# A change to a kernel

A Trainium2 kernel in raw Bass. Each change is traced through the code before it is run; then its result is given, and at the end why.

## The inputs

From the reference program:

~~~python
D_MODEL = 1024
BATCH = 1
SEQ = 512
DEPTH = 2
GRID_W = 64
CTX_LEN = 256
N_MIXERS = 3
HEAD_DIM = 64
ROPE_BASE = 10000.0
ROPE_PAIRS_PER_AXIS = HEAD_DIM // 4
Q_BLOCK = 128
NORM_EPS = 1e-6
NEG_INF = -1e30
DIFF_HEADS = D_MODEL // (2 * HEAD_DIM)
NA_HEADS = D_MODEL // HEAD_DIM
NA_KH_MAX = 8
NA_KW = 16
SWA_HEADS = D_MODEL // HEAD_DIM
SWA_KV_HEADS = SWA_HEADS // 4
SWA_WINDOW = 128
D_FF = 2816
CONV_W = 3
N_LAYERS_A = (DEPTH + N_MIXERS - 1) // N_MIXERS
N_LAYERS_B = (DEPTH + N_MIXERS - 2) // N_MIXERS
N_LAYERS_C = (DEPTH + N_MIXERS - 3) // N_MIXERS
DEPTH_2 = 1
CHUNK = 64
F_TINY = 1e-30
DN_HEADS = 4
DN_DK = 128
DN_DV = 128
DN_QK = DN_HEADS * DN_DK
DN_V = DN_HEADS * DN_DV
CONV_K = 3
HG_HEADS = 4
HG_DK = 128
HG_DV = 128
HG_K = HG_HEADS * HG_DK
HG_V = HG_HEADS * HG_DV
N_GROUPS = 4
EXPERTS_PER_GROUP = 8
N_EXPERTS = N_GROUPS * EXPERTS_PER_GROUP
TOP_K_IN_GROUP = 2
D_EXPERT = D_MODEL // 2
MOE_BLOCK = 128
N_IN = sum(IN_SIZES)
F32 = jnp.float32
def setup_inputs(seed=0):
    out = dict(first_inputs(seed))
    for name, value in second_inputs(seed + 1).items():
        if name != "x":
            out[name + "_2"] = value
    return out
def setup_inputs(seed=0):
    import zlib
    import numpy as np
    out = dict(_drawn_inputs(seed))
    spreads = {}
    factors = {'ffn_conv_b': 2.927,
     'ctx_2': 6.583,
     'c_ctx_2': 8.0,
     'b_ada_2': 2.958,
     'g_mix_2': 7.435,
     'g_ffn_2': 4.584,
     'g_final_2': 7.38,
     'dn_norm_g_2': 8.0,
     'hg_norm_g_2': 8.0,
     'b_router_grp_2': 37.717,
     'b_router_exp_2': 43.872}
    for name, (base, spread) in spreads.items():
        noise = np.random.default_rng([zlib.crc32(name.encode()), seed]).standard_normal(out[name].shape)
        drawn = base * np.exp(spread * noise) if base else spread * noise
        out[name] = jnp.asarray(drawn.astype(out[name].dtype))
    for name, factor in factors.items():
        out[name] = (out[name] * factor).astype(out[name].dtype)
    return out
~~~

## The kernel

This version passes the check below. Parts that the changes do not touch are left out, as marked.

~~~python
from contextlib import ExitStack, contextmanager
import concourse.bass as bass
import numpy as np
from concourse import mybir
from concourse.alu_op_type import AluOpType as ALU
ACT = mybir.ActivationFunctionType
F32 = mybir.dt.float32
FR = mybir.dt.float32r
U32 = mybir.dt.uint32
I32 = mybir.dt.int32
AX_X = mybir.AxisListType.X
P = 128
D = 1024
KD = D // P
TX, TC = 512, 256
TT = TX + TC
NTX, NTC = TX // P, TC // P
NT = NTX + NTC
GRID_W = 64
# ... lines 20 to 22 left out
NF = FF // P
EPS = 1e-6
NEG = -1e30
LAM_INIT = 0.8 - 0.6 * float(np.exp(-0.3 * 0))
KW = 16
KH = 8
NSLOT = 14
# ... lines 30 to 39 left out
LEVELS = 7
# ... lines 41 to 44 left out
TOPK = 2
# ... lines 46 to 65 left out
ROWS = {}
_at = 0
for _n, _k in (("lam", 4 * HD), ("a_log", 8), ("dt_bias", 8), ("b_router", NG + NE)):
    ROWS[_n] = (_at, _k)
# ... lines 70 to 132 left out
    window = np.where(ok, 0.0, NEG)
# ... lines 134 to 144 left out
    def sem(self, name):
        self.n += 1
        self.fresh.append(self.nc.alloc_semaphore(f"{name}_{self.n}"))
        return self.fresh[-1]
    def sb(self, ctx, name, shape, dt=F32):
        self.n += 1
        t = ctx.enter_context(self.nc.sbuf_tensor(f"{name}_{self.n}", shape, dt))
        self.place[t.name] = self.nc.sbuf_base - 4 * int(np.prod(shape[1:]))
        return t
# ... lines 154 to 156 left out
    def ps(self, ctx, name, shape, dt=F32):
        self.n += 1
        return ctx.enter_context(self.nc.psum_tensor(f"{name}_{self.n}", shape, dt))
    def const(self, name):
        at, k = CONST[name]
        return self.consts[:, at:at + k]
# ... lines 163 to 170 left out
        mine, self.fresh = self.fresh, []
# ... lines 172 to 191 left out
        def _(sp):
            sp.dma_start(K.vecs[:], vecs).then_inc(loaded, 16)
            sp.wait_ge(loaded, 16)
        @block.scalar
        def _(act):
            act.wait_ge(loaded, 16)
            nc.scalar.activation(K.cond[:], K.vec("c", 0, 4 * KD), ACT.Silu).then_inc(siluc, 1)
            act.wait_ge(siluc, 1)
        @block.vector
        def _(dve):
            dve.wait_ge(loaded, 16)
            nc.vector.tensor_scalar(K.subln[:], K.vec("subln"), 1.0 - LAM_INIT, None, ALU.mult)
            dve.drain()
# ... lines 205 to 211 left out
    ident = K.const("ident")
# ... lines 213 to 217 left out
        both = K.sb(ctx, "ada_both", [P, KD, 4], FR)
        row = K.sb(ctx, "ada_row", [4, n_cols])
        acc = K.ps(ctx, "ada_acc", [P, U, 512])
        turned = K.ps(ctx, "ada_turned", [P, n_cols // P, 4])
# ... lines 222 to 224 left out
        block = ctx.enter_context(K.block())
        @block.sync
        def _(sp):
            with sp.Fori(0, n_groups // U) as it:
                for u in range(U):
                    sp.wait_ge(acc_full[u], it + 1)
                    sp.dma_start(wt[u][:], wv[:, :, at((it * U + u) * G, G)]).then_inc(w_full[u], 16)
# ... lines 232 to 296 left out
        self.K, self.ring, self.weights, self.segments = K, ring, weights, segments
        self.jobs = [(layer, s, b) for layer, s, blocks in segments for b in blocks]
        self.count = len(self.jobs)
# ... lines 300 to 331 left out
        self.done = min(self.done + n, self.count)
# ... lines 333 to 339 left out
def norm(K, src, dst, weight, scale_at, shift_at, mod=True):
# ... lines 341 to 349 left out
        sq, summed, inv, root, scaled, gained, done = (
            K.sem("norm_" + n) for n in ("sq", "summed", "inv", "root", "scaled", "gained", "done"))
        block = ctx.enter_context(K.block())
# ... lines 353 to 368 left out
        def _(pe):
            for c in range(KD):
                pe.wait_ge(sq, c + 1)
                for s, a, b in parts:
                    last = nc.tensor.matmul(ss[:, a:b], ones, squares[:, c, a:b], start=(c == 0), stop=(c == KD - 1))
            last.then_inc(summed, 1)
# ... lines 375 to 392 left out
    def __init__(self, K, ctx, weight, scale_at, shift_at, ctx_tokens, by_column=False):
        self.K, self.weight, self.scale_at, self.shift_at, self.by_column = K, weight, scale_at, shift_at, by_column
# ... lines 395 to 427 left out
        for s, _, _ in self.spans:
# ... lines 429 to 456 left out
def features(K, h, w, segments, tok, evac, first=None, aside=None):
# ... lines 458 to 470 left out
        block = ctx.enter_context(K.block())
# ... lines 472 to 544 left out
def token_rows(K, h, w, col0, n_cols, tiles, dst, aside=None, also=()):
# ... lines 546 to 557 left out
        block = ctx.enter_context(K.block())
# ... lines 559 to 621 left out
def rope(K, qk, n_chunks):
    nc = K.nc
    with ExitStack() as ctx:
        turned = [K.sb(ctx, f"turned{u}", [P, 1, TX]) for u in range(2)]
# ... lines 626 to 629 left out
        block = ctx.enter_context(K.block())
        @block.tensor
        def _(pe):
            with pe.Fori(0, n_chunks // 2) as it:
                for u in range(2):
                    pe.wait_ge(acc_free[u], it + 1)
                    nc.tensor.matmul(acc[:, u, :], K.rotary[:, 2 * TX:2 * TX + P], qk[:, at(it * 2 + u), 0:TX],
                                     start=True, stop=True).then_inc(acc_full[u], 1)
        @block.vector
        def _(dve):
            for u in range(2):
                dve.sem_inc(acc_free[u], 1)
            with dve.Fori(0, n_chunks // 2) as it:
                for u in range(2):
                    part = qk[:, at(it * 2 + u), 0:TX]
# ... lines 645 to 663 left out
        block = ctx.enter_context(K.block())
        @block.sync
        def _(sp):
            for n in range(KD):
                if n >= 2:
                    sp.wait_ge(acc_full[n % 2], n // 2 + 1)
                sp.dma_start(wt[n % 2][:], wv[:, :, n * P:(n + 1) * P]).then_inc(w_full[n % 2], 16)
        @block.scalar
        def _(act):
            for n in range(KD):
                act.wait_ge(w_full[n % 2], n // 2 * 16 + 16)
                nc.scalar.copy(wh[n % 2][:], wt[n % 2][:]).then_inc(w_hi[n % 2], 1)
        @block.gpsimd
        def _(pool):
            with pool.Fori(0, KD // 2) as it:
                for u in range(2):
                    pool.wait_ge(w_hi[u], it + 1)
                    lo_of(nc.gpsimd, wl[u][:], wt[u][:], wh[u][:]).then_inc(w_split[u], 1)
# ... lines 682 to 711 left out
def ffn(K, first, w_up, w_down, counts, taps, bias, gate_at, tok, aside, urgent, context=None):
# ... lines 713 to 721 left out
    for p, count in enumerate(counts):
        pieces.append((p, n0, count, n0 // 2 + p * DOWN))
        n0 += count
    with ExitStack() as ctx:
# ... lines 726 to 743 left out
        block = ctx.enter_context(K.block())
# ... lines 745 to 782 left out
        def _(pool):
            pool.wait_ge(up_hi[0], 1)
            lo_of(nc.gpsimd, wl[0][:], wt[0][:], wh[0][:]).then_inc(up_split[0], 1)
        @block.tensor
        def _(pe):
            first.tensor(pe, sums)
            for p, n0, count, v0 in pieces:
                with pe.Fori(0, count // 2) as it:
                    for u in range(2):
                        pe.wait_ge(up_split[u], it + (n0 // 2 + 1))
                        pe.wait_ge(acc_free[u], it + (v0 + 1))
                        for s in range(2):
                            for c in range(KD):
                                if (p, u, s) == (0, 0, 0):
                                    pe.wait_ge(first.ready, c + 1)
# ... lines 798 to 813 left out
        def _(act):
            def hi_up(v, u):
                act.wait_ge(up_full[u], v * 32 + 32)
                nc.scalar.copy(wh[u][:], wt[u][:]).then_inc(up_hi[u], 1)
            def hi_down(count, v, u):
                act.wait_ge(down_full[u], v * 16 + 16)
                nc.scalar.copy(dh[u][:, 0:count, :], dt[u][:, 0:count, :]).then_inc(down_hi[u], 1)
            def pair(n0, v0, it, more):
                for u in range(2):
# ... lines 823 to 827 left out
                    for s in range(2):
                        last = nc.scalar.activation(conv[:, u, s, :], acc[:, u, s, 0:tok], ACT.Identity,
                                                    bias=K.vecs[:, at(n + (b0 + n0 + s * NF))],
                                                    scale=K.vecs[:, at(n + (tap0 + n0 + 2 * NF + s * NF))])
# ... lines 832 to 913 left out
def head_norm(K, src, chunks, tok, dst, a, eps, gain, sums=None):
    nc = K.nc
    parts = ((0, TX), (TX, TT)) if tok == TT else ((0, tok),)
    pick, ident = K.const("pick"), K.const("ident")
    with ExitStack() as ctx:
# ... lines 919 to 922 left out
        rows = K.sb(ctx, "hn_rows", [chunks, chunks], FR)
        ss = K.ps(ctx, "hn_ss", [P, 1024])
        spread = K.ps(ctx, "hn_spread", [P, 2, 1024])
        if sums is not None:
            floor = K.sb(ctx, "hn_floor", [chunks, tok])
            turned = K.ps(ctx, "hn_turned", [P, 1024])
            floor_full = K.sem("hn_floor")
        sq_full, summed, inv, root, split, spread_full, done = (
            K.sem("hn_" + n) for n in ("sq", "summed", "inv", "root", "split", "spread", "done"))
        block = ctx.enter_context(K.block())
        @block.scalar
        def _(act):
            for n in range(chunks):
                if n >= 2:
                    act.wait_ge(summed, n - 1)
                nc.scalar.activation(sq[:, n % 2, :], src[:, n, 0:tok], ACT.Square).then_inc(sq_full, 1)
            act.wait_ge(inv, 1)
            nc.scalar.activation(rstd[:], rstd[:], ACT.Sqrt).then_inc(root, 1)
        @block.tensor
        def _(pe):
# ... lines 943 to 953 left out
            for n in range(chunks):
                if n >= 2:
                    pe.wait_ge(done, n - 1)
# ... lines 957 to 962 left out
        def _(dve):
            if sums is not None:
                dve.wait_ge(floor_full, 1)
                nc.vector.tensor_copy(rstd[:], turned[0:chunks, 0:tok])
# ... lines 967 to 976 left out
            nc.vector.tensor_copy(rows[:], ident[0:chunks, 0:chunks])
# ... lines 978 to 980 left out
            lo_of(nc.vector, root_lo[:], rstd[:], root_hi[:]).then_inc(split, 1)
            for n in range(chunks):
                dve.wait_ge(spread_full, n + 1)
                nc.vector.scalar_tensor_tensor(dst[:, n, 0:tok], src[:, n, 0:tok], gain[n], spread[:, n % 2, 0:tok],
                                               ALU.mult, ALU.mult).then_inc(done, 1)
            dve.drain()
def differential(K, q, k, v, o, rs):
# ... lines 988 to 1000 stand in the diff
        S = K.ps(ctx, "scores", [P, 2, 3 * 512])
        R = K.ps(ctx, "turned", [P, 2, 512])
# ... lines 1003 to 1010 stand in the diff
        @block.tensor
        def _(pe):
            def scores(g):
                hh, qt = divmod(g, NT)
                b = g % 2
                if g >= 2:
                    pe.wait_ge(e_done, g - 1)
                low, high = (q[64 * j:64 * j + 64, hh, qt * P:(qt + 1) * P] for j in range(2))
                if qt < NTX:
                    nc.tensor.matmul(S[:, b, TX:TT], low, k[0:64, hh, TX:TT], start=True, stop=True).then_inc(first_half, 1)
                    nc.tensor.matmul(S[:, b, 0:TX], low, k[0:64, hh, 0:TX], start=True, stop=True)
                    nc.tensor.matmul(S[:, b, TT + TC:2 * TT], high, k[64:128, hh, TC:TT], start=True, stop=True)
                    pe.wait_ge(first_half, hh * NTX + qt + 1)
                    nc.tensor.matmul(S[:, b, TT:TT + TC], high, k[64:128, hh, 0:TC], start=True, stop=True).then_inc(s_ready, 1)
# ... lines 1025 to 1067 stand in the diff
            prod = prob[:, 0, 0, 0:2 * HD].rearrange("p (a d) -> p a d", a=2)
            nc.vector.tensor_tensor(prod, lv[:, :, 0], lv[:, :, 1], ALU.mult)
            dve.drain()
            nc.vector.tensor_reduce(mx[:, 0, :], prod, AX_X, ALU.add)
            dve.drain()
            dve.sem_inc(lam_ready, 1)
            dve.wait_ge(lam_ready, 2)
            nc.vector.scalar_tensor_tensor(lam[:], nm[:, 0, 1:2], LAM_INIT, nm[:, 0, 0:1], ALU.subtract, ALU.subtract)
            dve.drain()
            dve.sem_inc(lam_ready, 1)
            def maxima(g):
                qt, b = g % NT, g % 2
                dve.wait_ge(s_ready, g + 1)
                nc.vector.tensor_reduce(mx[:, b, :], keys(b, qt), AX_X, ALU.max)
                dve.drain()
                nc.vector.tensor_scalar(nm[:, b, :], mx[:, b, :], -scale, None, ALU.mult).then_inc(m_ready, 1)
            def weigh(g):
                hh, qt = divmod(g, NT)
                b = g % 2
                lo = 0 if qt < NTX else TX
                dve.wait_ge(e_done, g + 1)
                nc.vector.reciprocal(inv[:, b:b + 1], rs[:, 1, qt, hh:hh + 1])
                dve.drain()
                nc.vector.scalar_tensor_tensor(part[:, b:b + 1], rs[:, 0, qt, hh:hh + 1], lam[:], inv[:, b:b + 1], ALU.mult, ALU.mult)
                dve.drain()
                nc.vector.scalar_tensor_tensor(prob[:, b, 0, lo:], prob[:, b, 1, lo:], part[:, b:b + 1], prob[:, b, 0, lo:],
                                               ALU.mult, ALU.add).then_inc(a_ready, 1)
            maxima(0)
            for g in range(STEPS):
                if g + 1 < STEPS:
# ... lines 1098 to 1100 left out
        def _(act):
            act.wait_ge(lam_ready, 1)
            nc.scalar.activation(nm[:, 0, :], mx[:, 0, :], ACT.Exp)
            act.drain()
            act.sem_inc(lam_ready, 1)
            act.wait_ge(lam_ready, 3)
            def exps(g):
                hh, qt = divmod(g, NT)
                b = g % 2
# ... lines 1110 to 1163 stand in the diff
        def _(sp):
# ... lines 1165 to 1178 stand in the diff
                hh, qt = divmod(g, NTX)
                b = g % 2
                if g >= 2:
                    pe.wait_ge(e_done, g - 1)
                low, high = (q[64 * j:64 * j + 64, hh, qt * P:(qt + 1) * P] for j in range(2))
                nc.tensor.matmul(S[:, b, TX:TT], low, k[0:64, hh, TX:TT], start=True, stop=True).then_inc(first_half, 1)
                nc.tensor.matmul(S[:, b, 0:TX], low, k[0:64, hh, 0:TX], start=True, stop=True)
# ... lines 1186 to 1245 stand in the diff
                                        ALU.add).then_inc(biased, 1)
                dve.drain()
                nc.vector.tensor_reduce(mx[:, b, :], both(b), AX_X, ALU.max)
                dve.drain()
                nc.vector.tensor_scalar(nm[:, b, :], mx[:, b, :], -scale, None, ALU.mult).then_inc(m_ready, 1)
            def weigh(g):
# ... lines 1252 to 1280 stand in the diff
                                         accum_out=rs[:, b, j:j + 1])
# ... lines 1282 to 1301 stand in the diff
        kind = "a" if i == 0 else "b"
        tok = TT if i == 0 else TX
        start = ((K.x[:], io["xT"].rearrange("(c p) t -> p c t", p=P)), (K.consts[:], io["consts"]), (K.rows[:], io["rows"]))
        K.mod = K.mods[:, i]
        with ExitStack() as ctx:
            if i == 0:
                K.rotary = K.sb(ctx, "rotary", [P, 2 * TX + P])
                ada(K, io["ada_first"], start + ((K.rotary[:], io["rotary"]),))
                qk = K.sb(ctx, "qk", [P, 2 * KD, TT])
                q, k = qk[:, 0:KD, :], qk[:, KD:2 * KD, :]
            else:
                q, k = K.sb(ctx, "q", [P, KD, tok]), K.sb(ctx, "k", [P, KD, TT])
            v = K.sb(ctx, "v", [P, NT, D])
            w = io[kind + "_wqkv"][0]
            bias = K.sb(ctx, "bias", [P, 2, 2, NSLOT, GRID_W]) if i == 1 else None
            with ExitStack() as proj:
                h = Normed(K, proj, f"norm_mix{i}", 8, 0, True)
                if i == 0:
                    features(K, h.parts, w, ((0, 2 * KD),), TT, lambda n, sums: nc.scalar.copy(qk[:, at(n), :], sums), first=h,
                             aside=(4, io["ada_t"], (0, 0, range(ADA_FIRST, 4 * KD)), (0, 1, range(ADA_FIRST, 4 * KD))))
                else:
                    features(K, h.parts, w, ((0, KD),), tok, lambda n, sums: nc.scalar.copy(q[:, at(n), :], sums), first=h)
                    features(K, h.parts, w, ((D, KD),), TT, lambda n, sums: nc.scalar.copy(k[:, at(n), :], sums))
# ... lines 1325 to 1345 left out
def dn_inputs(K, first, w, dst, masks):
# ... lines 1347 to 1352 left out
    with ExitStack() as ctx:
# ... lines 1354 to 1366 left out
        block = ctx.enter_context(K.block())
        @block.sync
        def _(sp):
            with sp.Fori(0, n_chunks // 2) as it:
                for u in range(2):
                    sp.wait_ge(acc_full[u], it + 1)
                    sp.dma_start(wt[u][:], wv[:, :, at((it * 2 + u) * P, P)]).then_inc(w_full[u], 16)
            sp.dma_start(*masks).then_inc(level_full, 16)
            sp.wait_ge(level_full, 16)
        @block.gpsimd
        def _(pool):
            with pool.Fori(0, n_chunks // 2) as it:
                for u in range(2):
                    pool.wait_ge(w_hi[u], it + 1)
                    lo_of(nc.gpsimd, wl[u][:], wt[u][:], wh[u][:]).then_inc(w_split[u], 1)
        @block.tensor
        def _(pe):
# ... lines 1384 to 1386 left out
            with pe.Fori(0, n_chunks // 2) as it:
                for u in range(2):
                    pe.wait_ge(w_split[u], it + 1)
                    pe.wait_ge(acc_free[u], it + 1)
                    for c in range(KD):
                        if u == 0:
                            pe.wait_ge(first.ready, c + 1)
# ... lines 1394 to 1398 left out
        def _(act):
            for u in range(2):
                act.sem_inc(out[u], 1)
            def hi_weights(it, u):
                act.wait_ge(w_full[u], it * 16 + 16)
                nc.scalar.copy(wh[u][:], wt[u][:]).then_inc(w_hi[u], 1)
            def pair(it, more):
                for u in range(2):
# ... lines 1407 to 1411 left out
                    nc.scalar.activation(conv[:, u, :], acc[:, u, 0:TT], ACT.Identity,
                                         scale=K.vecs[:, at(n + (tap0 + n_chunks))]).then_inc(mid[u], 1)
                    act.wait_ge(acc_free[u], it + 2)
                    nc.scalar.activation(dst[:, at(n), :], conv[:, u:u + 1, :], ACT.Silu).then_inc(out[u], 1)
# ... lines 1416 to 1440 left out
def dn_gates(K, h, w, beta, g):
    nc = K.nc
    with ExitStack() as ctx:
# ... lines 1444 to 1448 left out
        rows = K.sb(ctx, "ba_rows", [16, TT])
        acc = K.ps(ctx, "ba_acc", [P, NT, 16])
        flat = K.ps(ctx, "ba_flat", [P, 1024])
        flat_ready, rows_ready = K.sem("ba_flat"), K.sem("ba_rows")
        w_full, w_split, summed, biased, exped, done = (
            K.sem("ba_" + n) for n in ("w", "split", "summed", "biased", "exped", "done"))
        block = ctx.enter_context(K.block())
        @block.sync
        def _(sp):
            sp.dma_start(wt[:], w[:, C_BA:C_BA + 16].rearrange("(c p) n -> p c n", p=P)).then_inc(w_full, 16)
# ... lines 1459 to 1467 left out
                last = nc.tensor.transpose(acc[:, t, :], rows[:, t * P:(t + 1) * P], K.const("ident")[0:16, 0:16])
            last.then_inc(summed, 1)
        @block.vector
        def _(dve):
# ... lines 1472 to 1476 left out
            nc.vector.tensor_copy(rows[:], flat[0:16, 0:TT]).then_inc(rows_ready, 1)
# ... lines 1478 to 1481 left out
            nc.vector.scalar_tensor_tensor(e[:], y[:], -1.0, y[:], ALU.mult, ALU.min).then_inc(biased, 1)
# ... lines 1483 to 1489 left out
        def _(act):
            act.wait_ge(biased, 1)
# ... lines 1492 to 1511 left out
def deltanet(K, qkv, beta, g, o):
    nc = K.nc
    NS = 2 * NT
    UNITS, HALF = LEVELS * 2, NT // 2
    TURNS = UNITS - 2
    ident = K.const("ident")
    incl = K.incl.rearrange("p (d i) -> p d i", d=2)
    strict = K.const("strict").rearrange("p (d i) -> p d i", d=2).bitcast(U32)
    turned = lambda s: (1 - s // NT) * NT + s % NT
    def last_column(t, d):
        return t[:, d * NT:(d + 1) * NT, last_of(d)]
    with ExitStack() as ctx:
        qs = K.sb(ctx, "dn_q", [P, NTX, P])
        ks, vs, kt, vt = (K.sb(ctx, "dn_" + n, [P, NT, P]) for n in ("k", "v", "kt", "vt"))
# ... lines 1526 to 1535 left out
        S = K.sb(ctx, "dn_S", [P, 2, 2, P])
# ... lines 1537 to 1542 left out
        staged, gc_ready, dt_ready, exps, tm_ready, tm_out, gram_ready, beta_ready, a_built = (
            K.sem("dn_" + n) for n in ("staged", "gc", "dt", "exps", "turned", "turned_out", "gram", "beta", "a_built"))
        al_ready, p_ready, p_out, x_ready, y_ready, t_done, u_done, v_out, kv_ready, w_ready, w_out, head_done = (
# ... lines 1546 to 1549 left out
        block = ctx.enter_context(K.block())
        @block.sync
        def _(sp):
            sp.wait_ge(zero_ready, 1)
            for rows, first in ((K.x_rows, 0), (K.y_rows, NE)):
                for b in range(first, NE + NOVER):
                    sp.dma_start(rows[b * MB:(b + 1) * MB, :].rearrange("p (s n) -> p s n", n=256),
                                 zero[0:MB].unsqueeze(1).broadcast_to([MB, D // 256, 256])).then_inc(K.x_zeroed, 16)
            sp.wait_ge(K.x_zeroed, 16 * K.n_zeroing)
        @block.gpsimd
        def _(pool):
            nc.gpsimd.memset(zero[:], 0.0).then_inc(zero_ready, 1)
            with pool.Fori(0, HEADS) as it:
# ... lines 1563 to 1569 left out
                for n in range(LEVELS):
                    for q in range(2):
                        own = slice(HALF * q, HALF * (q + 1))
# ... lines 1573 to 1581 left out
                    if n in (2, 3):
                        own = slice((n - 2) * NT, (n - 1) * NT)
# ... lines 1584 to 1588 left out
                    if n in (5, 6):
                        own = slice((n - 5) * NT, (n - 4) * NT)
# ... lines 1591 to 1686 left out
        def _(act):
            for d in range(2):
                act.sem_inc(vn_out[d], 1)
            with act.Fori(0, HEADS) as it:
# ... lines 1691 to 1711 left out
                for n in range(2, UNITS):
                    lev, q = divmod(n, 2)
                    own = slice(HALF * q, HALF * (q + 1))
# ... lines 1715 to 1727 left out
        def _(dve):
# ... lines 1729 to 1731 left out
            with dve.Fori(0, HEADS) as it:
# ... lines 1733 to 1749 left out
                for d in range(2):
                    own = slice(d * NT, (d + 1) * NT)
# ... lines 1752 to 1817 left out
        block = ctx.enter_context(K.block())
# ... lines 1819 to 1823 left out
        def _(sp):
            for g in range(GROUPS):
                if g >= 2:
                    sp.wait_ge(acc_full[NT - 1], g - 1)
                sp.dma_start(wt[g % 2][:], wv[:, :, C_HF + g * G:C_HF + (g + 1) * G]).then_inc(w_full[g % 2], 16)
# ... lines 1829 to 1903 left out
        def _(pool):
            pool.wait_ge(bound, 1)
            for g in range(GATES):
                pool.wait_ge(sig, g + 1)
                nc.gpsimd.tensor_tensor(kk[:, :, columns(g)], kk[:, :, columns(g)], bounds(oml, g), ALU.mult)
            pool.drain()
# ... lines 1910 to 1914 left out
def hgrn(K, q, fi, kk, o, tables):
    nc = K.nc
    NS = 2 * NT
    UNITS = 1 + LEVELS
    EARLY = 4
    PASSES = 2 * NTX
    ident = K.const("ident")
    strict = K.const("strict").rearrange("p (d i) -> p d i", d=2)
    masks = K.folded.bitcast(U32)
    with ExitStack() as ctx:
# ... lines 1925 to 1929 left out
        E = [K.sb(ctx, "hg_" + n, [P, EARLY * 2 * TX + P]) for n in ("early", "late")]
        egl = K.sb(ctx, "hg_egl", [P, 2, NTC])
        kl, ql = (K.sb(ctx, "hg_" + n, [P, 2, TX]) for n in ("kl", "ql"))
        S = ekd[:].rearrange("p (d t) i -> p d t i", d=2)
# ... lines 1934 to 1939 left out
        e_full, e_out, kl_ready, ql_ready, a_ready, a_out = (
            K.sem("hg_" + n) for n in ("e_full", "e_out", "kl", "ql", "att", "att_out"))
# ... lines 1942 to 1945 left out
        block = ctx.enter_context(K.block())
# ... lines 1947 to 1949 left out
        def _(sp):
            for part in range(2):
                own = slice(part * EARLY * P, (part + 1) * EARLY * P)
                sp.dma_start(spans[:, :, own], tables[:, :, own]).then_inc(spans_full[part], 16)
        @block.gpsimd
        def _(pool):
            for it in range(HEADS):
                pool.wait_ge(ekd_ready, it + 1)
                nc.gpsimd.tensor_tensor(kd[:, 0:NT, :], kk[:, :, it * P:(it + 1) * P], ekd[:, 0:NT, :],
                                        ALU.mult).then_inc(weighed, 1)
                pool.wait_ge(e_out, it * 2 * PASSES + 2 * PASSES)
                for d in range(2):
                    nc.gpsimd.tensor_tensor(qe[:, d], q[:, it, :], egc[:, d, :], ALU.mult).then_inc(qe_ready, 1)
# ... lines 1963 to 2120 left out
        block = ctx.enter_context(K.block())
        @block.vector
        def _(dve):
            for c in range(2 * HEADS):
                nc.vector.tensor_tensor(a[:, c, :], a[:, c, :], b[:, c, :], ALU.mult).then_inc(ready, 1)
            for c in range(0, 2 * HEADS, 2):
                dve.wait_ge(hi_ready, c + 1)
                lo_of(nc.vector, lo[:, c, :], a[:, c, :], hi[:, c, :])
            dve.drain()
        @block.scalar
        def _(act):
            for c in range(2 * HEADS):
                act.wait_ge(ready, c + 1)
                nc.scalar.copy(hi[:, c, :], a[:, c, :]).then_inc(hi_ready, 1)
        @block.gpsimd
        def _(pool):
            for c in range(1, 2 * HEADS, 2):
                pool.wait_ge(hi_ready, c + 1)
                lo_of(nc.gpsimd, lo[:, c, :], a[:, c, :], hi[:, c, :])
            pool.drain()
# ... lines 2141 to 2155 left out
        block = ctx.enter_context(K.block())
        @block.sync
        def _(sp):
            with sp.Fori(0, KD // 2) as it:
                for u in range(2):
                    cols = at((it * 2 + u) * P, P)
                    sp.wait_ge(acc_full[u], it + 1)
                    for s in range(2):
                        sp.dma_start(wg[u][:, :, s, :], gv[:, :, s, cols]).then_inc(w_full[u], 16)
                        sp.dma_start(wb[u][:, s], bv[s][:, :, cols]).then_inc(w_full[u], 16)
        @block.gpsimd
        def _(pool):
            with pool.Fori(0, KD // 2) as it:
                for u in range(2):
                    pool.wait_ge(w_hi[u], it + 1)
                    lo_of(nc.gpsimd, wgl[u][:], wg[u][:], wgh[u][:])
                    lo_of(nc.gpsimd, wbl[u][:], wb[u][:], wbh[u][:])
                    pool.drain()
                    pool.sem_inc(w_split[u], 1)
# ... lines 2175 to 2210 left out
        def _(dve):
            for u in range(2):
                dve.sem_inc(out[u], 1)
            with dve.Fori(0, KD // 2) as it:
                for u in range(2):
                    dve.wait_ge(sig_full[u], it + 1)
                    nc.vector.tensor_tensor(sig[:, u], sig[:, u], acc[:, u, 2:4, :], ALU.mult)
                    dve.drain()
                    nc.vector.tensor_tensor(m[:, at(it * 2 + u), :], sig[:, u, 0:1, :], sig[:, u, 1:2, :], ALU.add).then_inc(out[u], 1)
def moe(K, h, w_router, w_experts, x_rows, y_rows, gate, dest, blocks, raw, sc):
    nc = K.nc
    ident = K.const("ident")
    low = [K.lo(t) for t in raw]
    with ExitStack() as ctx:
        w_full, logits, shifted, exps, shifted2, exps2, assigned, counts, be_ready, bp_ready, dest_ready, turned, rows_out, routed = (
            K.sem("rt_" + n) for n in ("w", "logits", "shifted", "exps", "shifted2", "exps2", "assigned", "counts", "be", "bp",
                                       "dest", "turned", "rows", "routed"))
# ... lines 2228 to 2235 left out
        rows = K.sb(sc, "h_rows", [P, NTX, D])
# ... lines 2237 to 2272 left out
        block = ctx.enter_context(K.block())
# ... lines 2274 to 2279 left out
        def slot(u, j):
            return place(u, j) % RING
# ... lines 2282 to 2357 left out
        def _(act):
            act.wait_ge(shifted, 1)
            nc.scalar.activation(eg[:], g1[:], ACT.Exp).then_inc(exps, 1)
            act.wait_ge(shifted2, 1)
            nc.scalar.activation(p[:], p[:], ACT.Exp).then_inc(exps2, 1)
            for t in range(NTX):
                act.wait_ge(turned, t + 1)
                nc.scalar.copy(rows[:, t, :], tp[:, t % 2, :]).then_inc(rows_out, 1)
# ... lines 2366 to 2481 left out
            def turn(it, u):
                pe.wait_ge(x_full[u], it * 16 + 16)
                pe.sem_inc(x_seen, 1)
                for c in range(KD):
                    last = nc.tensor.transpose(xt[:, c, 0:MB], xr[u][:, c * P:(c + 1) * P], ident[0:MB, 0:MB])
                last.then_inc(x_turned, 1)
# ... lines 2488 to 2573 left out
            def take(it, u, done, again=True):
                act.wait_ge(used, done + LEAD + 1)
                if again:
                    act.wait_ge(y_stored[u], it * 16)
                nc.scalar.copy(y[u][:], yp[0:MB, :]).then_inc(y_out, 1)
# ... lines 2579 to 2694 left out
    ident = K.const("ident")
    with ExitStack() as ctx:
        rows = K.sb(ctx, "cmb_rows", [P, TOPK, NTX, D])
# ... lines 2698 to 2700 left out
        summed, turned, out = (K.sem("cmb_" + n) for n in ("summed", "turned", "out"))
        block = ctx.enter_context(K.block())
        @block.gpsimd
        def _(pool):
            for t in range(NTX):
                for k in range(TOPK):
                    nc.gpsimd.indirect_dma_start(out=rows[:, k, t, :], out_offset=None, in_=y_rows,
                                                 in_offset=bass.IndirectOffsetOnAxis(ap=dest[:, k, t:t + 1], axis=0)).then_inc(got[t], 16)
# ... lines 2709 to 2722 left out
        def _(pe):
            pe.wait_ge(summed, NTX)
            for n in range(KD):
                if n >= 2:
                    pe.wait_ge(out, n - 1)
                for t in range(NTX):
                    last = nc.tensor.transpose(tp[:, n % 2, 0, t * P:(t + 1) * P], f[:, t, n * P:(n + 1) * P], ident)
                last.then_inc(turned, 1)
# ... lines 2731 to 2733 left out
    K.mod = K.mods[:, 2]
# ... lines 2735 to 2738 left out
        K.folded = masks[:, 0:LEVELS * P].rearrange("p (n i) -> p n i", n=LEVELS)
        K.lb = masks[:, LEVELS * P:LEVELS * P + HEADS * P]
        K.incl = masks[:, LEVELS * P + HEADS * P:]
# ... lines 2742 to 2790 left out
        def _(sp):
            sp.dma_start(out.rearrange("(c p) t -> p c t", p=P), K.x[:, :, 0:TX]).then_inc(stored, 16)
            sp.wait_ge(stored, 16)
def program(nc, io, out):
    with ExitStack() as whole:
        K = Core(nc)
        K.x = K.sb(whole, "x", [P, KD, TT])
        K.consts = K.sb(whole, "consts", [P, N_CONST])
        K.vecs = K.sb(whole, "vecs", [P, N_VEC])
        K.rows = K.sb(whole, "rows", [P, N_ROW])
        K.cond = K.sb(whole, "cond", [P, 4 * KD])
        K.mods = K.sb(whole, "mods", [P, 3, 2, 48])
        K.c_rows = io["c_rows"]
        K.subln = K.sb(whole, "subln", [P, 1])
        K.x_rows = nc.dram_tensor("x_rows", (NSL, D), F32, kind="Internal").ap()
        K.y_rows = nc.dram_tensor("y_rows", (NSL, D), F32, kind="Internal").ap()
        K.x_zeroed = nc.alloc_semaphore("x_rows_zeroed")
# ... lines 2808 to 2813 left out
    rows = lambda a: np.ascontiguousarray(a).reshape(-1, P)
# ... lines 2815 to 2833 left out
    bias = wide[:, :, np.where(inside, dx, 2 * KW - 1)]
# ... lines 2835 to 2847 left out
    out["rows"] = np.tile(np.concatenate([line[n].reshape(-1) for n in ROWS])[None], (P, 1))
# ... lines 2849 to 2868 left out
~~~

## The check

Each version is built for the chip and then run in the instruction-level simulator with its race detector on. The run must end, and the outputs must be finite and agree with the reference within bounds. A version can fail by a data race, a semaphore race, a deadlock, NaN or inf, wrong values, a read of memory that it has not written, or a refusal by the build. The simulator fills memory that was never written with NaN and refuses most reads of bytes that still belong to an earlier tile.

## Change 1, to the kernel above

~~~diff
--- before.py
+++ after.py
@@ -988,13 +988,10 @@
     nc = K.nc
     scale = HD ** -0.5
     HH, STEPS = KD, KD * NT
-    TURNS = 2 * NTX + NTC
-    UNITS = TURNS + 2
     ident = K.const("ident")
     with ExitStack() as ctx:
         prob = K.sb(ctx, "prob", [P, 2, 2, TT])
-        pT = K.sb(ctx, "pT", [P, NT, TX])
-        pTc = K.sb(ctx, "pTc", [P, NTC, TC])
+        pT = K.sb(ctx, "pT", [P, 2, NT, P])
         mx, nm = (K.sb(ctx, n, [P, 2, 2]) for n in ("mx", "nm"))
         inv, part = (K.sb(ctx, n, [P, 2]) for n in ("inv", "part"))
         lam = K.sb(ctx, "lam", [P, 1])
@@ -1003,8 +1000,6 @@
         first_half, s_ready, m_ready, e_done, a_ready, t_ready, t_out, lam_ready = (
             K.sem("att_" + n) for n in ("first_half", "scores", "max", "exp", "probs", "turned", "turned_out", "lam"))
         block = ctx.enter_context(K.block())
-        def units_of(qt):
-            return [(2 * qt + i, 3 * i, 3) for i in range(2)] if qt < NTX else [(NTX + qt, NTX, NTC)]
         def keys(b, qt):
             both = S[:, b, :].rearrange("p (j k) -> p j k", j=2)
             return both if qt < NTX else both[:, :, TX:TT]
@@ -1025,43 +1020,29 @@
                 else:
                     nc.tensor.matmul(S[:, b, TX:TT], low, k[0:64, hh, TX:TT], start=True, stop=True)
                     nc.tensor.matmul(S[:, b, TT + TX:2 * TT], high, k[64:128, hh, TX:TT], start=True, stop=True).then_inc(s_ready, 1)
-            def slot(hh, u):
-                n = hh * UNITS + u
-                if n >= 2:
-                    pe.wait_ge(t_out, n - 1)
-                return R[:, n % 2, :]
             def turn(g):
+                pe.wait_ge(a_ready, g + 1)
+                for kt in range(0 if g % NT < NTX else NTX, NT):
+                    last = nc.tensor.transpose(R[:, kt // 3, kt % 3 * P:(kt % 3 + 1) * P], prob[:, g % 2, 0, kt * P:(kt + 1) * P], ident)
+                last.then_inc(t_ready, 1)
+            def values(g):
                 hh, qt = divmod(g, NT)
-                pe.wait_ge(a_ready, g + 1)
-                for u, first, count in units_of(qt):
-                    out = slot(hh, u)
-                    for i in range(count):
-                        kt = first + i
-                        last = nc.tensor.transpose(out[:, i * P:(i + 1) * P], prob[:, g % 2, 0, kt * P:(kt + 1) * P], ident)
+                pe.wait_ge(t_out, 2 * g + 1)
+                first = 0 if qt < NTX else NTX
+                for kt in range(first, NT):
+                    last = nc.tensor.matmul(R[:, 0, 3 * P:4 * P], v[:, kt, hh * P:(hh + 1) * P], pT[:, g % 2, kt, :],
+                                            start=(kt == first), stop=(kt == NT - 1))
+                if g == STEPS - 1:
                     last.then_inc(t_ready, 1)
-            def values(hh):
-                pe.wait_ge(t_out, hh * UNITS + TURNS)
-                mine = slice(hh * P, (hh + 1) * P)
-                out = slot(hh, TURNS)
-                for kt in range(NT):
-                    last = nc.tensor.matmul(out, v[:, kt, mine], pT[:, kt, :], start=(kt == 0), stop=(kt == NT - 1))
-                last.then_inc(t_ready, 1)
-                out = slot(hh, TURNS + 1)
-                for kt in range(NTC):
-                    last = nc.tensor.matmul(out[:, 0:TC], v[:, NTX + kt, mine], pTc[:, kt, :], start=(kt == 0), stop=(kt == NTC - 1))
-                last.then_inc(t_ready, 1)
             for g in range(2):
                 scores(g)
             for g in range(STEPS):
-                last_of_head = g % NT == NT - 1
-                if last_of_head:
-                    turn(g)
                 if g + 2 < STEPS:
                     scores(g + 2)
-                if not last_of_head:
-                    turn(g)
-                else:
-                    values(g // NT)
+                if g >= 1:
+                    values(g - 1)
+                turn(g)
+            values(STEPS - 1)
         @block.vector
         def _(dve):
             lv = K.row("lam").rearrange("p (a b d) -> p a b d", a=2, b=2)
@@ -1110,54 +1091,50 @@
                 lo = 0 if qt < NTX else TX
                 act.wait_ge(m_ready, g + 1)
                 if g >= 2:
-                    act.wait_ge(t_ready, (g - 2) // NT * UNITS + units_of((g - 2) % NT)[-1][0] + 1)
+                    act.wait_ge(t_ready, g - 1)
                 for j in range(2):
                     nc.scalar.activation(prob[:, b, j, lo:], keys(b, qt)[:, j, :], ACT.Exp, bias=nm[:, b, j:j + 1], scale=scale,
                                          accum_out=rs[:, j, qt, hh:hh + 1])
                 act.drain()
                 act.sem_inc(e_done, 1)
             def take(g):
+                act.wait_ge(t_ready, g + 1)
+                if g % NT < NTX:
+                    nc.scalar.copy(pT[:, g % 2].rearrange("p (h k) q -> p h (k q)", h=2), R[:, :, 0:3 * P]).then_inc(t_out, 1)
+                else:
+                    nc.scalar.copy(pT[:, g % 2, NTX:NT, :].rearrange("p k q -> p (k q)"), R[:, 1, P:3 * P]).then_inc(t_out, 1)
+            def outputs(g):
                 hh, qt = divmod(g, NT)
-                for u, first, count in units_of(qt):
-                    n = hh * UNITS + u
-                    act.wait_ge(t_ready, n + 1)
-                    dst = pT[:, first:first + count, qt * P:(qt + 1) * P] if qt < NTX else pTc[:, :, (qt - NTX) * P:(qt - NTX + 1) * P]
-                    nc.scalar.copy(dst, R[:, n % 2, 0:count * P].rearrange("p (k q) -> p k q", k=count)).then_inc(t_out, 1)
-            def outputs(hh):
-                for i, (a, b) in enumerate(((0, TX), (TX, TT))):
-                    n = hh * UNITS + TURNS + i
-                    act.wait_ge(t_ready, n + 1)
-                    nc.scalar.copy(o[:, hh, a:b], R[:, n % 2, 0:b - a]).then_inc(t_out, 1)
+                act.wait_ge(t_ready, g + 2)
+                nc.scalar.copy(o[:, hh, qt * P:(qt + 1) * P], R[:, 0, 3 * P:4 * P]).then_inc(t_out, 1)
             exps(0)
             for g in range(STEPS):
                 if g + 1 < STEPS:
                     exps(g + 1)
-                if g % NT == 0 and g > 0:
-                    outputs(g // NT - 1)
                 take(g)
-            outputs(HH - 1)
+                if g >= 1:
+                    outputs(g - 1)
+            outputs(STEPS - 1)
 def neighbourhood(K, q, k, v, o, bias, bias_rows):
     nc = K.nc
     scale = HD ** -0.5
     HH, STEPS = KD, KD * NTX
-    TURNS = 3 * NTX
-    ROWS = NTX
     ident = K.const("ident")
-    window = K.const("window").unsqueeze(1).broadcast_to([P, 2 * NSLOT, GRID_W])
+    window = K.const("window").unsqueeze(1).broadcast_to([P, NSLOT, GRID_W])
     with ExitStack() as ctx:
         prob = K.sb(ctx, "prob", [P, 2, 2, TT])
-        pT = K.sb(ctx, "pT", [P, 2 * NT, TX])
-        share = K.sb(ctx, "share", [P, TX])
+        pT = K.sb(ctx, "pT", [P, 2, 2 * NT, P])
+        both_parts = K.sb(ctx, "both_parts", [P, 2, 2 * P])
         mx, nm, rs, rr = (K.sb(ctx, n, [P, 2, 2]) for n in ("mx", "nm", "rs", "rr"))
         W = K.sb(ctx, "weights", [P, 2, 2, HD])
         S = K.ps(ctx, "scores", [P, 2, 3 * 512])
         R = K.ps(ctx, "turned", [P, 2, 512])
-        first_half, s_ready, biased, m_ready, e_done, w_ready, t_ready, t_out, pv, pv_out, bias_ready = (
-            K.sem("nat_" + n) for n in ("first_half", "scores", "biased", "max", "exp", "weights", "turned", "turned_out", "pv", "pv_out",
-                                        "bias_ready"))
+        first_half, s_ready, biased, m_ready, e_done, w_ready, x_ready, x_out, o_done = (
+            K.sem("nat_" + n) for n in ("first_half", "scores", "biased", "max", "exp", "weights", "values", "values_out", "done"))
+        turned = [K.sem("nat_turned") for _ in range(3)]
+        turned_out = [K.sem("nat_turned_out") for _ in range(3)]
         bias_full = [K.sem("nat_bias") for _ in range(2)]
         block = ctx.enter_context(K.block())
-        flat = lambda u: bias[:, u].rearrange("p j s k -> p (j s) k")
         def both(b):
             return S[:, b, :].rearrange("p (j k) -> p j k", j=2)
         @block.sync
@@ -1165,14 +1142,6 @@
             for hh in range(2, HH):
                 sp.wait_ge(biased, (hh - 1) * NTX)
                 sp.dma_start(bias[:, hh % 2], bias_rows[hh]).then_inc(bias_full[hh % 2], 16)
-        @block.gpsimd
-        def _(pool):
-            for hh in range(1, HH):
-                if hh >= 2:
-                    pool.wait_ge(bias_full[hh % 2], (hh // 2) * 16)
-                nc.gpsimd.tensor_scalar(flat(hh % 2), flat(hh % 2), 1.0 / scale, None, ALU.mult)
-                pool.drain()
-                nc.gpsimd.tensor_tensor(flat(hh % 2), flat(hh % 2), window, ALU.add).then_inc(bias_ready, 1)
         @block.tensor
         def _(pe):
             def scores(g):
@@ -1186,60 +1155,54 @@
                 nc.tensor.matmul(S[:, b, TT + TC:2 * TT], high, k[64:128, hh, TC:TT], start=True, stop=True)
                 pe.wait_ge(first_half, g + 1)
                 nc.tensor.matmul(S[:, b, TT:TT + TC], high, k[64:128, hh, 0:TC], start=True, stop=True).then_inc(s_ready, 1)
-            def slot(hh, u):
-                n = hh * (TURNS + ROWS + 1) + u
-                if u >= 2 or hh == 0:
-                    if u >= 2:
-                        pe.wait_ge(t_out, hh * (TURNS + ROWS) + u - 1)
-                elif u == 0:
-                    pe.wait_ge(t_out, hh * (TURNS + ROWS))
-                else:
-                    pe.wait_ge(pv_out, hh)
-                return R[:, n % 2, :]
-            def turn(g):
-                hh, qt = divmod(g, NTX)
+            def turn(g, i):
                 pe.wait_ge(e_done, g + 1)
-                for i in range(3):
-                    out = slot(hh, 4 * qt + i)
-                    for c in range(4):
-                        j, kt = divmod(4 * i + c, NT)
-                        last = nc.tensor.transpose(out[:, c * P:(c + 1) * P], prob[:, g % 2, j, kt * P:(kt + 1) * P], ident)
-                    last.then_inc(t_ready, 1)
-                out = slot(hh, 4 * qt + 3)
+                if i == 0 and g >= 1:
+                    pe.wait_ge(turned_out[2], g)
+                elif i == 1 and g >= 1:
+                    pe.wait_ge(x_out, g)
+                elif i == 2:
+                    pe.wait_ge(turned_out[0], g + 1)
+                for c in range(4):
+                    j, kt = divmod(4 * i + c, NT)
+                    last = nc.tensor.transpose(R[:, i % 2, c * P:(c + 1) * P], prob[:, g % 2, j, kt * P:(kt + 1) * P], ident)
+                last.then_inc(turned[i], 1)
+            def values(g):
+                hh = g // NTX
+                pe.wait_ge(turned_out[1], g + 1)
                 pe.wait_ge(w_ready, g + 1)
-                nc.tensor.matmul(out[:, 0:P], W[:, g % 2].rearrange("p j d -> p (j d)"), ident, start=True, stop=True).then_inc(t_ready, 1)
-            def values(hh):
-                pe.wait_ge(t_out, (hh + 1) * (TURNS + ROWS))
-                out = slot(hh, TURNS + ROWS)
+                nc.tensor.matmul(R[:, 1, 0:P], W[:, g % 2].rearrange("p j d -> p (j d)"), ident, start=True, stop=True)
+                pe.wait_ge(turned_out[2], g + 1)
                 for kt in range(NT):
                     for j in range(2):
-                        rows = slice(64 * j, 64 * j + 64)
-                        last = nc.tensor.matmul(out[rows, :], v[:, kt, hh * P + 64 * j:hh * P + 64 * j + 64], pT[:, j * NT + kt, :],
-                                                start=(kt == 0), stop=(kt == NT - 1))
-                last.then_inc(pv, 1)
+                        last = nc.tensor.matmul(R[64 * j:64 * j + 64, 1, P:2 * P], v[:, kt, hh * P + 64 * j:hh * P + 64 * j + 64],
+                                                pT[:, g % 2, j * NT + kt, :], start=(kt == 0), stop=(kt == NT - 1))
+                last.then_inc(x_ready, 1)
             for g in range(2):
                 scores(g)
-            for g in range(STEPS):
-                last_of_head = g % NTX == NTX - 1
-                if last_of_head:
-                    turn(g)
+            for g in range(STEPS + 1):
+                if g >= 1:
+                    turn(g - 1, 1)
+                    turn(g - 1, 2)
                 if g + 2 < STEPS:
                     scores(g + 2)
-                if not last_of_head:
-                    turn(g)
-                else:
-                    values(g // NTX)
+                if g < STEPS:
+                    turn(g, 0)
+                if g >= 1:
+                    values(g - 1)
         @block.vector
         def _(dve):
-            nc.vector.tensor_scalar(flat(0), flat(0), 1.0 / scale, None, ALU.mult)
-            dve.drain()
-            nc.vector.tensor_tensor(flat(0), flat(0), window, ALU.add)
-            dve.drain()
+            def ready_bias(hh, j):
+                mine = bias[:, hh % 2, j]
+                if hh >= 2:
+                    dve.wait_ge(bias_full[hh % 2], (hh // 2) * 16)
+                nc.vector.scalar_tensor_tensor(mine, mine, 1.0 / scale, window, ALU.mult, ALU.add)
+                dve.drain()
+            for j in range(2):
+                ready_bias(0, j)
             def maxima(g):
                 hh, qt = divmod(g, NTX)
                 b, top = g % 2, KH - 2 - 2 * qt
-                if qt == 0 and hh >= 1:
-                    dve.wait_ge(bias_ready, hh)
                 dve.wait_ge(s_ready, g + 1)
                 image = both(b)[:, :, 0:TX]
                 nc.vector.tensor_tensor(image, image, bias[:, hh % 2, :, top:top + GRID_H, :].rearrange("p j s k -> p j (s k)"),
@@ -1252,29 +1215,33 @@
                 b = g % 2
                 dve.wait_ge(e_done, g + 1)
                 if g >= 2:
-                    dve.wait_ge(t_ready, (g - 1) * 4)
+                    dve.wait_ge(x_ready, g - 1)
                 nc.vector.reciprocal(rr[:, b, :], rs[:, b, :])
                 dve.drain()
                 nc.vector.tensor_copy(W[:, b], rr[:, b, :].unsqueeze(2).broadcast_to([P, 2, HD])).then_inc(w_ready, 1)
-            def outputs(hh):
-                n = hh * (TURNS + ROWS + 1) + TURNS + ROWS
-                dve.wait_ge(pv, hh + 1)
-                nc.vector.tensor_tensor(o[:, hh, :], R[:, n % 2, :], share[:], ALU.mult).then_inc(pv_out, 1)
+            def outputs(g):
+                hh, qt = divmod(g, NTX)
+                dve.wait_ge(x_out, g + 1)
+                nc.vector.tensor_tensor(o[:, hh, qt * P:(qt + 1) * P], both_parts[:, g % 2, P:2 * P], both_parts[:, g % 2, 0:P],
+                                        ALU.mult).then_inc(o_done, 1)
             maxima(0)
             for g in range(STEPS):
                 if g + 1 < STEPS:
                     maxima(g + 1)
                 weigh(g)
-                if g % NTX == 0 and g > 0:
-                    outputs(g // NTX - 1)
-            outputs(HH - 1)
+                if g % NTX in (1, 2) and g // NTX + 1 < HH:
+                    ready_bias(g // NTX + 1, g % NTX - 1)
+                if g >= 2:
+                    outputs(g - 2)
+            for g in range(STEPS - 2, STEPS):
+                outputs(g)
         @block.scalar
         def _(act):
             def exps(g):
                 b = g % 2
                 act.wait_ge(m_ready, g + 1)
                 if g >= 2:
-                    act.wait_ge(t_ready, (g - 1) * 4)
+                    act.wait_ge(turned[2], g - 1)
                     act.wait_ge(w_ready, g - 1)
                 for j in range(2):
                     nc.scalar.activation(prob[:, b, j, :], both(b)[:, j, :], ACT.Exp, bias=nm[:, b, j:j + 1], scale=scale,
@@ -1282,20 +1249,22 @@
                 act.drain()
                 act.sem_inc(e_done, 1)
             def take(g):
-                hh, qt = divmod(g, NTX)
-                own = slice(qt * P, (qt + 1) * P)
                 for i in range(3):
-                    n = hh * (TURNS + ROWS + 1) + 4 * qt + i
-                    act.wait_ge(t_ready, g * 4 + i + 1)
-                    nc.scalar.copy(pT[:, 4 * i:4 * i + 4, own], R[:, n % 2, :].rearrange("p (k q) -> p k q", k=4)).then_inc(t_out, 1)
-                n = hh * (TURNS + ROWS + 1) + 4 * qt + 3
-                act.wait_ge(t_ready, g * 4 + 4)
-                nc.scalar.copy(share[:, own], R[:, n % 2, 0:P]).then_inc(t_out, 1)
+                    act.wait_ge(turned[i], g + 1)
+                    nc.scalar.copy(pT[:, g % 2, 4 * i:4 * i + 4, :].rearrange("p k q -> p (k q)"), R[:, i % 2, :]).then_inc(turned_out[i], 1)
+            def take_values(g):
+                act.wait_ge(x_ready, g + 1)
+                if g >= 2:
+                    act.wait_ge(o_done, g - 1)
+                nc.scalar.copy(both_parts[:, g % 2, :], R[:, 1, 0:2 * P]).then_inc(x_out, 1)
             exps(0)
-            for g in range(STEPS):
-                if g + 1 < STEPS:
-                    exps(g + 1)
-                take(g)
+            for g in range(1, STEPS + 1):
+                if g < STEPS:
+                    exps(g)
+                if g >= 2:
+                    take_values(g - 2)
+                take(g - 1)
+            take_values(STEPS - 1)
 def first_block(K, io):
     nc = K.nc
     for i in range(2):
~~~

### Trace

1. Hunks in order.
 - differential allocations: `TURNS`, `UNITS`, `pTc` go; `pT` becomes [P,2,6,128].
 - `units_of` goes.
 - differential PE: `slot` goes; `turn(g)` writes columns 0:384 of R banks 0 and 1; `values(g)` per step writes R bank 0, columns 384:512; `t_ready`, `t_out` recounted.
 - differential ACT: `exps` wait, `take`, and `outputs` per step.
 - neighbourhood allocations: `share` goes, `both_parts` [P,2,256] is new, `pT` [P,2,12,128], `window` broadcast to 14 slots, semaphores `x_ready`, `x_out`, `o_done`, `turned[3]`, `turned_out[3]`.
 - gpsimd block goes, with `bias_ready`; DVE gets `ready_bias`.
 - neighbourhood PE, DVE and ACT loops reordered.

2. Space and names. differential's `pT` falls from 12288+2048 to 6144 bytes per partition; neighbourhood's pair falls from 24576+2048 to 12288+2048. PSUM stays at 6+2 banks. The printed code has no remaining use of the removed names. Three printed-out lines in the DVE loop of differential are unchanged.

3. differential, `t_out` count. ACT runs take(0), take(1), outputs(0), take(2), outputs(1): counts 1, 2, 3, 4, 5. So take(g) is 2g for g≥1 and outputs(g-1) is 2g+1. `pe.wait_ge(t_out, 2 * g + 1)` gives for g=0: 1, take(0); g=1: 3, take(1) and outputs(0); g=47: 95, take(47) and outputs(46). Each wait covers both the pT copy and the previous output read.

4. Can turn(g) overwrite R under a reader? It has no `t_out` wait of its own. For g≥1 it follows values(g-1), which waited 2g-1, so take(g-1) and outputs(g-2) are done. outputs(g-1) reads bank 0 only at `t_ready` g+1, that is after turn(g) completed; matmuls complete in program order by the Trainium skill's TensorE page. The next PE write to R is values(g), held until outputs(g-1) is counted. No bank is shared at any moment.

5. Written bits in bank 0. values(g) starts a group in columns 384:512, clearing bits for the bank, not data. The transposes there have been copied already, and no other group is open until kt=5 closes it. The next transposes overwrite closed results only in other columns, so the result waiting for outputs(g) survives.

6. pT slots: take(g) writes slot g%2, last read by values(g-2). It waits for turn(g), later on PE than values(g-1). Ordered. prob: exps(g) waits `t_ready` g-1, which is turn(g-2), itself after weigh(g-2) through `a_ready`. Context steps (qt 4, 5) transpose kt 4, 5 to bank 1 columns 128:384; take copies `R[:, 1, P:3 * P]` into pT 4:6 and values reads 4:6 only. Shapes agree: [P,2,384] both sides for image steps.

7. differential deadlock. PE: scores(2), turn(0), scores(3), values(0), turn(1), scores(4), values(1). ACT: exps(0), exps(1), take(0), exps(2), take(1), outputs(0). values(0) needs take(0), which needs turn(0): earlier. values(1) needs outputs(0), which needs turn(1): earlier. End: values(47) needs outputs(46), at `t_ready` 48 = turn(47); its own increment makes 49, which outputs(47) waits for. It closes.

8. Does writing `o` tile by tile harm q or k? If o shared bytes with q, tile qt has been read by scores(g) already, so that is safe. Sharing with k would be unsafe, as later query tiles of the head still read all keys. The call is among the left-out lines, so this cannot be settled; the parameters are separate names.

9. neighbourhood bias. ready_bias(0,0), (0,1) run first; head 1 at g=1, 2, before maxima(4) at g=3. Head 2 at g=5, 6: `bias_full[0]`≥16, whose DMA needs `biased`≥4, met by maxima(3) at g=2. Head 7 at g=25, 26: `bias_full[1]`≥48 from heads 3, 5, 7. Heads 0 and 1 were read without a DMA wait by the removed code too, so their bytes predate the block; the fill itself is left out. DMA for hh overwrites slot hh%2 only after the last maxima of hh-2. `mine` and `window` are both [P,14,64] in SBUF from partition 0; the drain follows. Scaling and addition equal the old two operations.

10. neighbourhood banks. turn(g,0) in bank 0 waits `turned_out[2]`≥g; turn(g,2) in bank 0 waits `turned_out[0]`≥g+1; turn(g,1) in bank 1 waits `x_out`≥g; values(g) in bank 1 waits `turned_out[1]`≥g+1. Each is the last ACT reader of that bank, and DVE no longer touches R.

11. Does the PV group damage the share columns 0:128 of bank 1? The j=0 start clears bits in quadrants 0 and 1, j=1 in quadrants 2 and 3; the Trainium skill's PSUM page says bits, not data, are cleared, and groups in different quadrants are independent. The share product is a closed group. All these matmuls use K=128, so no two row tiles meet in the bank.

12. Slots. pT: take(g) waits turn(g,0) at the earliest, issued at PE trip g after values(g-2) in trip g-1. W: weigh(g) waits `x_ready` g-1, values(g-2). `both_parts`: take_values(g) waits `o_done` g-1, outputs(g-2). prob: exps(g) waits `turned[2]` g-1. rs: `w_ready` g-1 kept. Every parity reuse has its wait.

13. neighbourhood deadlock. ACT: exps(0), exps(1), take(0), exps(2), take_values(0), take(1). PE trip 1: turn(0,1), turn(0,2), scores(3), turn(1,0), values(0). take(0) frees turn(0,2) by its first copy; values(0) needs weigh(0), after maxima(1). turn(1,1) needs take_values(0), which needs values(0). Middle: take_values(g) needs outputs(g-2), in DVE trip g after weigh(g), needing exps(g), earlier on ACT. Last: PE trip 32 does turn(31,1) at `x_out` 31, turn(31,2), values(31); take_values(31) needs `o_done` 30, outputs(29) in trip 31. outputs(30), (31) then finish. No cycle.

14. Semaphore origins: each has one incrementing engine (or one DMA in flight), with monotone waits. Nothing found fails. The riskiest new access is turn(g) without its own wait, closed by the `t_out` wait in values(g-1); the unseen placement of `o` is the leftover doubt. The forecast is a pass.

Verdict before the run: it passes the check (chance of passing: 88 in 100).

### Result

The version passed the check. It also gave the right result on a Trainium2 chip.

## Why change 1 passed

A near version failed with a data race:

~~~text
PsumBankConflict: PSUM bank conflict (core 0): Activation READ(turned_150) and the earlier PE WRITE(turned_150) both use PSUM bank 6, partitions 0-31, and nothing orders them: the earlier instruction is PE instruction #1551 and engine Activation is only synchronized with PE instructions through #1548.
Prior Instruction I-1606 :  PE Matmult out=[dt.float32@turned_150_set+256:[[1024, 128], [1, 128]]] in=[dt.float32@consts_2_set:[[636, 128], [1, 128]], dt.float32@prob_142_set+1792:[[3072, 128], [1, 128]]] start_tensor_calc=True stop_tensor_calc=True is_transpose=True tile_size=(128, 128) tile_position=(0, 0) 
[cut]
~~~

From that version to this one (the hunks that bear on the fault; 10 others are left out):

~~~diff
--- before.py
+++ after.py
@@ -1023,6 +1023,4 @@
             def turn(g):
                 pe.wait_ge(a_ready, g + 1)
-                if g >= 1:
-                    pe.wait_ge(t_out, g)
                 for kt in range(0 if g % NT < NTX else NTX, NT):
                     last = nc.tensor.transpose(R[:, kt // 3, kt % 3 * P:(kt % 3 + 1) * P], prob[:, g % 2, 0, kt * P:(kt + 1) * P], ident)
@@ -1030,12 +1028,11 @@
             def values(g):
                 hh, qt = divmod(g, NT)
-                pe.wait_ge(t_out, g + 1)
-                if g >= 2:
-                    pe.wait_ge(pv_out, g - 1)
+                pe.wait_ge(t_out, 2 * g + 1)
                 first = 0 if qt < NTX else NTX
                 for kt in range(first, NT):
-                    last = nc.tensor.matmul(R[:, g % 2, 3 * P:4 * P], v[:, kt, hh * P:(hh + 1) * P], pT[:, g % 2, kt, :],
+                    last = nc.tensor.matmul(R[:, 0, 3 * P:4 * P], v[:, kt, hh * P:(hh + 1) * P], pT[:, g % 2, kt, :],
                                             start=(kt == first), stop=(kt == NT - 1))
-                last.then_inc(pv, 1)
+                if g == STEPS - 1:
+                    last.then_inc(t_ready, 1)
             for g in range(2):
                 scores(g)
@@ -1111,13 +1106,13 @@
             def outputs(g):
                 hh, qt = divmod(g, NT)
-                act.wait_ge(pv, g + 1)
-                nc.scalar.copy(o[:, hh, qt * P:(qt + 1) * P], R[:, g % 2, 3 * P:4 * P]).then_inc(pv_out, 1)
+                act.wait_ge(t_ready, g + 2)
+                nc.scalar.copy(o[:, hh, qt * P:(qt + 1) * P], R[:, 0, 3 * P:4 * P]).then_inc(t_out, 1)
             exps(0)
             for g in range(STEPS):
                 if g + 1 < STEPS:
                     exps(g + 1)
+                take(g)
                 if g >= 1:
                     outputs(g - 1)
-                take(g)
             outputs(STEPS - 1)
 def neighbourhood(K, q, k, v, o, bias, bias_rows):
~~~

PSUM bank order in `differential` could break most easily. The rule comes from the message and the Trainium skill's PSUM page: two engines must not touch one bank's quadrant unordered, disjoint columns included.

`outputs(g)` reads columns 384:512 of `R` bank 0, while the next step's transposes write columns 0:384 there when that step is an image step (a context step's transposes write bank 1 only). `act.wait_ge(t_ready, g + 2)` delays the read until `turn(g+1)` has completed. `pe.wait_ge(t_out, 2 * g + 1)` holds the next PE write to `R` until that read is counted.

In the near version, `outputs(g)` waited only `pv, g + 1`, which `values(g)` raises before PE goes on to `turn(g+1)`. That turn waited `t_out`, raised by `take`, not `pv_out`.

The message fits. Counting names from `prob_142`, `turned_150` is `R` in `differential`. Offset 1792 = 1536+256 means an odd step and kt=2, and +256 is bank 0. The read is likely `outputs` of the preceding even step, which then used `R[:, g % 2, ...]`, bank 0. #1548 is likely the last matmul of `values`, and #1551 the third transpose. `take` is excluded as reader because it waits for its turn. The message does not name the step.

The trace in hindsight. Step 4 decided it: "outputs(g-1) reads bank 0 only at `t_ready` g+1", with the next write to R held by values(g). Recounted, 2g-1 covers take(g-1) and outputs(g-2), and step 3's end value 95 is right.

Step 14 is false in "each has one incrementing engine": `lam_ready` is raised by `dve.sem_inc` and `act.sem_inc`, in turn. Step 2's "Three printed-out lines" is false too: those three lines are left out.

Step 8 rested on the left-out call and step 9 partly on the left-out fill of heads 0 and 1. The correct outputs settle that neither spoiled a value in these runs.

To carry over. When results and transposes share a PSUM bank in different columns, check that the evacuating copy waits for every write PE issues into that bank before it stalls, not merely for the producer of the columns it reads.
